# A change to a kernel

A Trainium2 kernel in raw Bass. Each change is traced through the code before it is run; then its result is given, and at the end why.

## The inputs

From the reference program:

~~~python
D_MODEL = 1024
BATCH = 1
SEQ = 512
DEPTH = 2
DEC_BATCH = 8
DEC_SEQ = 1
PAST_LEN = 256
PAGE_SIZE = 128
N_EVEN = (DEPTH + 1) // 2
N_ODD = DEPTH // 2
H_A = 4
DK_A = 64
DV_A = 2 * DK_A
Q_BLOCK = 128
H_B = 4
DK_B = 64
DV_B = 128
MLSTM_CHUNK = 128
GATE_CAP = 15.0
D_RNN = 1280
N_BLK = 5
BW = D_RNN // N_BLK
CONV_W = 4
LRU_C = 8.0
D_FF = -(-8 * D_MODEL // (3 * 256)) * 256
ALPHA = (2.0 * DEPTH) ** 0.25
BETA = (8.0 * DEPTH) ** -0.25
ALIBI_SLOPES = np.array([2.0 ** (-8.0 * (h + 1) / H_A) for h in range(H_A)], np.float32)
EVEN_SIZES = [H_A * 2 * DK_A, H_A * 2 * DK_A, H_A * DV_A, H_B * DK_B, H_B * DK_B, H_B * DV_B, H_B * DV_B, H_B, H_B]
EVEN_SPLITS = np.cumsum(EVEN_SIZES)[:-1].tolist()
P_EVEN = sum(EVEN_SIZES)
D_MIX_EVEN = H_A * DV_A + H_B * DV_B
kernel_name = "hybrid_diffattn_mlstm_rglru_decoder_step"
~~~

The reference program's inputs, by name, type and shape:

~~~text
x_prompt: float32 [1, 512, 1024]
x_sample: float32 [8, 1, 1024]
cache_k: float32 [1, 20, 128, 4, 2, 64]
cache_v: float32 [1, 20, 128, 4, 128]
state_C: float32 [1, 8, 4, 128, 64]
state_n: float32 [1, 8, 4, 64]
state_m: float32 [1, 8, 4]
state_h: float32 [1, 8, 1280]
state_conv: float32 [1, 8, 3, 1280]
page_table: int32 [8, 2]
c_prompt: float32 [1, 1024]
c_sample: float32 [8, 1024]
w_ada: float32 [2, 1024, 6144]
b_ada: float32 [2, 6144]
ln_g: float32 [2, 2, 1024]
ln_b: float32 [2, 2, 1024]
w_in_even: float32 [1, 1024, 3080]
w_out_even: float32 [1, 1024, 1024]
lam: float32 [1, 4, 64]
attn_norm_g: float32 [1, 128]
mlstm_norm_g: float32 [1, 4, 128]
b_i: float32 [1, 4]
b_f: float32 [1, 4]
w_in_odd: float32 [1, 1024, 2560]
w_out_odd: float32 [1, 1280, 1024]
conv_w: float32 [1, 4, 1280]
conv_b: float32 [1, 1280]
w_a: float32 [1, 5, 256, 256]
b_a: float32 [1, 1280]
w_x: float32 [1, 5, 256, 256]
b_x: float32 [1, 1280]
lru_lambda: float32 [1, 1280]
w_ffn_in: float32 [2, 1024, 5632]
w_ffn_out: float32 [2, 2816, 1024]
~~~

## The kernel

This version passes the check below. Parts that the changes do not touch are left out, as marked.

~~~python
from contextlib import ExitStack
import math
import numpy as np
import concourse.bass as bass
from concourse import mybir
F32 = mybir.dt.float32
F32R = mybir.dt.float32r
I32 = mybir.dt.int32
ACT = mybir.ActivationFunctionType
ALU = mybir.AluOpType
AX = mybir.AxisListType
P = 128
D = 1024
KD = D // P
# ... lines 15 to 32 left out
LAM_INIT = 0.2
BIG = 1e30
# ... lines 35 to 41 stand in the diff
def constants():
    c = np.zeros((P, C_END), np.float32)
# ... lines 44 to 55 left out
    for r in range(9):
        for j in range(4):
            c[32 * j + r, C_ADA + r] = 1.0
# ... lines 59 to 64 left out
def plan():
    st, use, order = {}, {}, []
    def one(*keys):
        for key in keys:
            use[key] = one.g
            one.g += 1
    one.g = 0
    def stage(name, n, k, m, uses):
        s = Stage(name, n, k, m, uses)
        s.c0, s.g0 = stage.c, one.g
        stage.c += n
        one.g += n * uses
        st[name] = s
# ... lines 78 to 100 stand in the diff
        if quarter == 0 and 1 <= h <= H:
            one(("mN", h - 1), ("mC", h - 1))
        if s < 16:
            if quarter == 0:
                one(("bc", h))
# ... lines 106 to 118 stand in the diff
    for t in range(8):
        one(("rb", t))
    stage("eout", 4, 8, 256, 2)
    one(("lnm", 0), ("lnq", 0))
    def ffn(l):
        for hf in range(2):
            stage(f"fi{l}{hf}", 11, 8, 256, 2)
            stage(f"fo{l}{hf}", 8, 11, 128, 1)
        one(("lnm", 2 * l + 1), ("lnq", 2 * l + 1))
    ffn(0)
    stage("oinx", 5, 8, 256, 2)
    stage("wax", 5, 4, 256, 4)
    stage("oing", 5, 8, 256, 2)
    one("osA", "osB")
    stage("oout", 8, 10, 128, 1)
    one(("lnm", 2), ("lnq", 2))
    ffn(1)
    one(*[("ty", i) for i in range(4)], "tys")
    return st, use, order
# ... lines 138 to 147 stand in the diff
        for c in range(s.c0, s.c0 + s.n):
            chunk_stage[c] = s
    n_chunks = len(chunk_stage)
    def is_ada(c):
        return chunk_stage[c].name[:3] == "ada"
    split_chunks = [c for c in range(n_chunks) if not is_ada(c)]
    split_index = {c: i for i, c in enumerate(split_chunks)}
    def chunk_last_use(c):
        s = chunk_stage[c]
        return s.g0 + (c - s.c0 + 1) * s.uses - 1
# ... lines 158 to 160 left out
    with ExitStack() as ctx:
# ... lines 162 to 165 left out
        raw = [sb(f"raw{i}", [P, SLOT]) for i in range(NRAW)]
        whi = [sb(f"whi{i}", [P, SLOT], F32R) for i in range(NSPLIT)]
        wlo = [sb(f"wlo{i}", [P, SLOT], F32R) for i in range(NSPLIT)]
        xT = sb("xT", [P, KD, 2, HT])
        cn = sb("cn", [P, C_END])
        modT = [sb(f"modT{l}", [P, 48, 9]) for l in range(2)]
        G9 = sb("G9", [P, 4, KD, 9])
        B9 = sb("B9", [P, 4, KD, 9])
        lnT = sb("lnT", [P, KD, 8])
        lnA = sb("lnA", [P, KD, 8])
        OT = sb("OT", [P, KR, 40])
        sp8 = sb("sp8", [P, 4, KR])
        bT = sb("bT", [P, 101])
# ... lines 179 to 194 left out
        cF = nc.alloc_sbuf_tensor_at("cF", [P, KD, 32], F32, offset=base)
# ... lines 196 to 210 left out
        UH, UL = at("UH", [P, KD, 2, HT], O_U, F32R), at("UL", [P, KD, 2, HT], O_U + 8 * HTB, F32R)
# ... lines 212 to 218 left out
        def am(name, shape, off, dt=F32):
            n = 4
            for x in shape[1:]:
                n *= x
            assert O_M + off + n <= O_L + 12 * HTB, name
            return at(name, shape, O_M + off, dt)
        vtok = am("vtok", [P, 4, 512], 0)
        bkv = am("bkv", [P, 4, 768], 8192)
        stok = am("stok", [P, 2048], 8192)
        rowc = am("rowc", [P, 2, SEQ], 29440)
        acol = am("acol", [P, 4, H], 33536)
        gst = sml[:, 16:24]
        ncT = am("ncT", [P, 1], 33632)
        wl = am("wl", [P, 4], 33664)
        kw = am("kw", [P, 4, DK], 33696)
        Cst = am("Cst", [P, H, DK], 53152)
        nst = am("nst", [P, H, DK], 54176)
        cmB = [am(f"cmB{i}", [P, 2, 512], 36768 + i * 4096) for i in range(2)]
        PTall = am("PT", [P, 1280], 20480)
        Ex = [am("Ex0", [P, 512], 25600), am("Ex1", [P, 512], 34720)]
        pt_off = [0, 512, 896, 1152]
        PT = [PTall[:, pt_off[i]:pt_off[i] + 512 - i * P] for i in range(4)]
        rows = am("rows", [P, 6, 2, HT], 36768)
        ktok = am("ktok", [P, 4, 512], 20480)
        Sb = [at(f"Sb{i}", [P, 2, 512], 8 * HTB + i * 4096) for i in range(2)]
# ... lines 244 to 250 stand in the diff
        stoks = am("stok_split", [P, 2, 1024], 16384, F32R)
        Vp = [at(f"Vp{i}", [P, NPG, 512], 6 * HTB + i * 4096) for i in range(4)]
        Vp += [am(f"Vp{4 + i}", [P, NPG, 512], i * 4096) for i in range(2)]
        Vp += [am(f"Vp{6 + i}", [P, NPG, 512], 16384 + i * 4096) for i in range(2)]
        qbc = am("qbc", [P, NS, 256], 24576)
        rmb = [am(f"rmb{i}", [P, 2, HT], 24576 + i * HTB) for i in range(2)]
        kbc = am("kbc", [P, NS, 256], 33280)
        Cs = am("Cs", [P, NS, 256], 41472)
        O_S = 49664
        Sc = am("Sc", [P, NPG, 64], O_S)
        Pq = am("Pq", [P, 257], O_S + 512)
        s8 = am("s8", [P, 64], O_S + 1568)
        CqS = am("CqS", [P, NS, H], O_S + 1824)
        wTs = am("wTs", [P, 3, 32], O_S + 1952)
        pks = am("pks", [P, NS, 16], O_S + 2336)
        Comb = am("Comb", [P, 32], O_S + 2848)
        sm8 = am("sm8", [P, 96], O_S + 2976)
        np8 = am("np8", [P, 512], O_S + 3360)
        t32 = am("t32", [P, 2, 32], O_S + 5408)
        cfac = am("cfac", [P, 2, 32], O_S + 5664)
        rsS = am("rsS", [P, 8, 2, HS], O_S + 5920)
# ... lines 272 to 294 left out
        raw_loaded = [sem(f"raw_loaded{i}") for i in range(NRAW)]
        hi_done, lo_done = sem("hi_done"), sem("lo_done")
        filled = sem("psum_filled")
        freed = [sem(f"psum_freed{i}") for i in range(NGRP)]
# ... lines 299 to 334 left out
        def ps(g):
            return psum[g % NGRP]
        def wait_filled(eng, g):
            eng.wait_ge(filled, g + 1)
        def free(ins, g):
            ins.then_inc(freed[g % NGRP], 1)
        def chain(eng, s):
            n = [0]
            def link(ins):
                n[0] += 1
                ins.then_inc(s, 1)
                eng.wait_ge(s, n[0])
# ... lines 347 to 356 left out
            return ps(g)[:, :, 0:HT]
# ... lines 358 to 364 stand in the diff
                return a["w_out_even"][0].rearrange("(k p) (c m) -> c p k m", p=P, m=256)
# ... lines 366 to 406 left out
        def raw_free(sp, gc, it=None):
# ... lines 408 to 411 left out
            if is_ada(old):
                t = chunk_stage[old]
                wait_filled(sp, mod_use(t, old - t.c0))
# ... lines 415 to 417 left out
        def _(sp):
            def load(s, c, it=None):
                gc = s.c0 + c
                slot = gc % NRAW
                raw_free(sp, gc, it)
                v = weight_view(s)
                if s.name[:2] == "fi":
                    src = v[bass.ds(c + it * NRAW, 1)].rearrange("a p k g m -> (a p) k g m") if it is not None else v[c]
                    dst = raw[slot][:].rearrange("p (k g m) -> p k g m", k=8, g=2)
                    for g in range(2):
                        sp.dma_start(dst[:, :, g], src[:, :, g]).then_inc(raw_loaded[slot], 16)
                else:
                    src = v[bass.ds(c + it * NRAW, 1)].rearrange("a p k m -> (a p) k m") if it is not None else v[c]
                    dst = raw[slot][:, 0:s.k * s.m].rearrange("p (k m) -> p k m", m=s.m)
                    kh = s.k // 2
                    sp.dma_start(dst[:, 0:kh], src[:, 0:kh]).then_inc(raw_loaded[slot], 16)
                    sp.dma_start(dst[:, kh:], src[:, kh:]).then_inc(raw_loaded[slot], 16)
            sp.dma_start(cn[:], a["consts"]).then_inc(consts_loaded, 16)
            for s in order:
                if s.name == "gate":
                    gc = s.c0
                    raw_free(sp, gc)
                    dst = raw[gc % NRAW][:, 0:64].rearrange("p (k g m) -> p k g m", k=8, g=2)
                    src = a["w_in_even"][0][:, E_COLS:E_COLS + 8].rearrange("(k p) (g m) -> p k g m", p=P, g=2)
                    for g in range(2):
                        sp.dma_start(dst[:, :, g], src[:, :, g]).then_inc(raw_loaded[gc % NRAW], 16)
                    continue
                if s.name == "wax":
                    for b in range(s.n):
                        gc = s.c0 + b
                        raw_free(sp, gc)
                        dst = raw[gc % NRAW][:, 0:1024].rearrange("p (g k m) -> p g k m", g=2, m=256)
                        for g, w in enumerate(("w_a", "w_x")):
                            sp.dma_start(dst[:, g], a[w][0, b].rearrange("(k p) m -> p k m", p=P)).then_inc(raw_loaded[gc % NRAW], 16)
# ... lines 452 to 457 stand in the diff
                    sp.dma_start(xtok[:], a["x_prompt"][0].rearrange("(b p) d -> p b d", p=P)).then_inc(x_loaded, 16)
                bodies = 0 if is_ada(s.c0) else (s.n - peel) // NRAW
                if bodies > 1:
                    with sp.Fori(0, bodies) as it:
                        for c in range(NRAW):
                            load(s, peel + c, it=it)
                    peel += bodies * NRAW
                for c in range(peel, s.n):
                    load(s, c)
                if s.name == "eout":
# ... lines 468 to 475 left out
        def _(pool):
# ... lines 477 to 483 left out
            pool.memset(cF[:], 0.0).then_inc(memset_done, 1)
# ... lines 485 to 587 left out
            for r in range(4):
                ln_sums(r)
                ln_center(r)
                if r == 1:
# ... lines 592 to 607 left out
                    for t in range(KR):
# ... lines 609 to 611 left out
                        else:
                            pool.wait_ge(freed[(s.g0 + t) % NGRP], (s.g0 + t) // NGRP + 1)
# ... lines 614 to 622 left out
        def middle_act(act, link, hi):
# ... lines 624 to 681 left out
            def unit_wT(u):
# ... lines 683 to 685 left out
                if u >= 2:
# ... lines 687 to 693 stand in the diff
                if s_ < 16:
# ... lines 695 to 702 left out
            hi(ada.c0 + ada.n)
            hi(ada.c0 + ada.n + 1)
# ... lines 705 to 708 left out
            nc.scalar.activation(selr[0:NS], cn[0:NS, C_SEL:C_SEL + NS * P], ACT.Identity).then_inc(tok_hi, 1)
# ... lines 710 to 758 left out
        use_gate = st["gate"].g0
        @block.scalar
        def _(act):
            link = chain(act, act_step)
            def hi(c):
                if c >= n_chunks or is_ada(c):
                    return
                s = chunk_stage[c]
                act.wait_ge(raw_loaded[c % NRAW], 32 * (c // NRAW + 1))
                w = split_index[c]
                if w >= NSPLIT:
                    wait_filled(act, chunk_last_use(split_chunks[w - NSPLIT]))
                if s.name == "gate":
                    src = raw[c % NRAW][:, 0:64].rearrange("p (k g m) -> p k g m", k=8, g=2)
                    dst = whi[w % 2][:, 0:1024].rearrange("p (k g m) -> p k g m", k=8, m=32)[:, :, 0:2, 0:4]
                    ins = nc.scalar.activation(dst, src, ACT.Identity)
                else:
                    f = chunk_floats(c)
                    ins = nc.scalar.activation(whi[w % 2][:, 0:f], raw[c % NRAW][:, 0:f], ACT.Identity)
                ins.then_inc(hi_done, 1)
                settled(act, hi_done)
# ... lines 780 to 788 left out
            g = use["tc"]
# ... lines 790 to 797 stand in the diff
                    if r >= 0 and q < 4 and t % 2:
# ... lines 799 to 801 left out
                        nc.scalar.activation(tok(ub[t % 2]), tok(nb[t % 2]), ACT.Identity, scale=G9[:, q, t, 0:1],
                                             bias=B9[:, q, t, 0:1]).then_inc(ut_ready, 1)
# ... lines 804 to 808 left out
                    if r >= 0:
                        act.wait_ge(n_ready, 8 * r + t + 1)
                        lt = lnT if r == 3 else lnA
# ... lines 812 to 825 left out
            def ffn(l):
                for hf in range(2):
                    s = st[f"fi{l}{hf}"]
                    for c in range(s.n):
                        k = (2 * l + hf) * KH + c
                        g = s.g0 + 2 * c
# ... lines 832 to 917 left out
            for t in range(KR):
# ... lines 919 to 925 left out
                if t == 5:
                    hi(s.c0 + 2)
# ... lines 928 to 935 left out
            hi(s.c0 + 3)
            for t in range(KR):
                if t >= 4 and t % 2 == 0:
                    hi(s.c0 + t // 2 + 2)
                g = s.g0 + t
# ... lines 941 to 954 left out
            for c in range(s.n):
                if c >= 1:
                    squares(2, c - 1)
                hi(s.c0 + c + 2)
            squares(2, KD - 1)
            ln_sqrt(2)
# ... lines 961 to 967 stand in the diff
            v.tensor_scalar(sml[0:4, 8:9], bgi[0:4, 0:1], 1.0 / 15.0, None, ALU.mult).then_inc(dve_q, 1)
# ... lines 969 to 982 left out
            one_row = ones[0:4, 0:1].broadcast_to([4, HALF])
# ... lines 984 to 992 left out
                                 rowc[0:4, 0].rearrange("p (a b) -> p a b", a=2), ALU.add))
# ... lines 994 to 1004 stand in the diff
            dve.wait_ge(freed[g % NGRP], g // NGRP + 1)
# ... lines 1006 to 1011 left out
            def scores(u):
# ... lines 1013 to 1017 left out
                dist = cn[:, C_DIST + 512 - n:C_DIST + 512].unsqueeze(1).broadcast_to([P, 2, n])
# ... lines 1019 to 1050 left out
            def state_keys(h):
# ... lines 1052 to 1054 left out
                v.tensor_tensor(kw[:], bkv[:, :, 512 + h * DK:512 + (h + 1) * DK],
                                wl[:].unsqueeze(2).broadcast_to([P, 4, DK]), ALU.mult).then_inc(pt_ready, 1)
                settled(dve, pt_ready)
            def head_end(h):
# ... lines 1059 to 1071 left out
                dve.wait_ge(freed[g % NGRP], g // NGRP + 1)
                v.memset(sml[:, 10:11], 0.0).then_inc(for_pe, 1)
# ... lines 1074 to 1084 stand in the diff
                    head_end(h - 1)
                if s_ >= 2:
                    outputs(s_ - 2)
                if s_ < 16:
# ... lines 1089 to 1105 stand in the diff
                free(v.tensor_copy(stok[0:NS, i * 1024:(i + 1) * 1024], ps(g)[0:NS].rearrange("p a b -> p (a b)")), g)
# ... lines 1107 to 1113 stand in the diff
                            stoks[0:NS, 0].bitcast(F32).rearrange("p (a c) -> p a c", a=2), ALU.subtract).then_inc(tok_lo, 1)
            settled(dve, tok_lo)
            for b in range(NS):
# ... lines 1117 to 1120 left out
                free(v.tensor_tensor(Kp[b % 2][:], Kp[b % 2][:], ps(g)[:, 0:1, :].broadcast_to([P, NPG, 512]), ALU.mult), g)
# ... lines 1122 to 1131 left out
            sel8 = cn[0:NS, C_SEL:C_SEL + 1024].rearrange("p (b m) -> p b m", b=8)
            link(v.tensor_tensor(s8[0:NS, 0:64].rearrange("p (b r) -> p b r", b=8), sel8[:, :, 0:8],
                                 sm8[0:NS, 40:48].unsqueeze(1).broadcast_to([NS, 8, 8]), ALU.mult))
            v.scalar_tensor_tensor(Comb[0:64], cn[0:64, C_COMB + 32:C_COMB + 64], neglam[0:64, 0:1],
                                   cn[0:64, C_COMB:C_COMB + 32], ALU.mult, ALU.add).then_inc(for_pe, 1)
# ... lines 1137 to 1140 left out
            free(v.scalar_tensor_tensor(Pq[0:64, 0:256], cn[0:64, C_DROW:C_DROW + 256], cn[0:64, C_SLOPE:C_SLOPE + 1],
# ... lines 1142 to 1249 left out
        def _(dve):
            link = chain(dve, dve_step)
            v = nc.vector
            def lo(c):
                if c >= n_chunks or is_ada(c):
                    return
                s = chunk_stage[c]
                w = split_index[c]
                dve.wait_ge(hi_done, w + 1)
                if s.name == "gate":
                    src = raw[c % NRAW][:, 0:64].rearrange("p (k g m) -> p k g m", k=8, g=2)
                    vh = whi[w % 2][:, 0:1024].rearrange("p (k g m) -> p k g m", k=8, m=32)[:, :, 0:2, 0:4]
                    vl = wlo[w % 2][:, 0:1024].rearrange("p (k g m) -> p k g m", k=8, m=32)[:, :, 0:2, 0:4]
                    ins = v.tensor_tensor(vl, src, vh.bitcast(F32), ALU.subtract)
                else:
                    f = chunk_floats(c)
                    ins = v.tensor_tensor(wlo[w % 2][:, 0:f], raw[c % NRAW][:, 0:f], whi[w % 2][:, 0:f].bitcast(F32),
                                          ALU.subtract)
                ins.then_inc(lo_done, 1)
                dve.wait_ge(lo_done, w + 1)
# ... lines 1270 to 1275 left out
            def setup_dve():
# ... lines 1277 to 1287 left out
                link(v.tensor_copy(lnT[:], rv[:, :, 8:16]))
# ... lines 1289 to 1295 left out
            def decay_and_lambda():
# ... lines 1297 to 1310 left out
                link(v.tensor_scalar(sp8[:, 3], sp8[:, 0], -8.0, None, ALU.mult))
# ... lines 1312 to 1354 stand in the diff
                    dve.wait_ge(uhi_ready, 8 * q + t + 1)
                    v.tensor_tensor(UL[:, t], ub[t % 2][:], UH[:, t].bitcast(F32), ALU.subtract).then_inc(ulo_ready, 1)
                    settled(dve, ulo_ready)
                for t in range(KD):
# ... lines 1359 to 1370 left out
                    link(v.tensor_tensor(stmp[:], smpl(n), G9[:, q, t, 1:9].rearrange("p (a b) -> p a b", a=2), ALU.mult))
                    if r < 0 or t % 2 == 0:
                        v.tensor_scalar(tok(ub[t % 2]), tok(n), G9[:, q, t, 0:1], B9[:, q, t, 0:1], ALU.mult, ALU.add)
                    v.tensor_tensor(smpl(ub[t % 2]), stmp[:], B9[:, q, t, 1:9].rearrange("p (a b) -> p a b", a=2),
# ... lines 1375 to 1378 left out
                if q < 4:
                    low(KD - 1)
                if r < 0:
                    link(v.tensor_scalar(xT[:], xT[:], ALPHA, None, ALU.mult))
            def residual(r, t, g, last):
                gt = modT[r // 2][:, (3 * (r % 2) + 2) * 8 + t]
                x = xT[:, t]
                wait_filled(dve, g)
                link(v.tensor_tensor(stmp[:], ps(g)[:, :, HALF:HT], gt[:, 1:9].rearrange("p (a b) -> p a b", a=2), ALU.mult))
                free(v.scalar_tensor_tensor(tok(x), ps(g)[:, :, 0:HALF], gt[:, 0:1], tok(x), ALU.mult, ALU.add), g)
# ... lines 1389 to 1415 left out
            def ffn(l):
                for hf in range(2):
                    s = st[f"fi{l}{hf}"]
                    for c in range(s.n):
# ... lines 1420 to 1428 left out
                        if c < s.n - 1:
                            lo(s.c0 + c + 2)
# ... lines 1431 to 1433 left out
                    lo(s.c0 + s.n + 1)
                    s = st[f"fo{l}{hf}"]
                    for c in range(s.n):
                        residual(2 * l + 1, c, s.g0 + c, hf == 1)
                        if hf == 0 or c < s.n - 1:
                            lo(s.c0 + c + 2)
# ... lines 1440 to 1443 left out
            for c in range(s.n):
                for m in range(2):
                    t, g = 2 * c + m, s.g0 + 2 * c + m
# ... lines 1447 to 1453 left out
                lo(s.c0 + c + 2)
            lo(st["gate"].c0 + 2)
            g = use["lam"]
# ... lines 1457 to 1463 stand in the diff
                    residual(0, 2 * c + m, s.g0 + 2 * c + m, True)
                if c < s.n - 1:
                    lo(s.c0 + c + 2)
# ... lines 1467 to 1470 left out
            def per_tile(col, n=NS):
                return OT[:, :, col:col + 1].broadcast_to([P, KR, n])
# ... lines 1473 to 1477 left out
            for c in range(s.n):
                for m in range(2):
                    t = 2 * c + m
                    g = s.g0 + t
# ... lines 1482 to 1492 left out
                lo(s.c0 + c + 2)
# ... lines 1494 to 1496 left out
            for b in range(st["wax"].n):
                lo(st["wax"].c0 + b + 2)
# ... lines 1499 to 1526 left out
            for t in range(KR):
                if t == 7:
                    lo(s.c0 + 6)
# ... lines 1530 to 1543 left out
            for c in range(s.n):
                residual(2, c, s.g0 + c, True)
                if c < s.n - 1:
                    lo(s.c0 + c + 2)
# ... lines 1548 to 1562 left out
            g = use["tys"]
# ... lines 1564 to 1570 stand in the diff
            begin(use["lam"])
# ... lines 1572 to 1587 stand in the diff
                for i in range(4):
                    T.transpose(ps(g)[:, 0, i * P:(i + 1) * P], blk(16 + i, tb), ident)
# ... lines 1590 to 1598 stand in the diff
            for tb in range(4):
                ins = T.transpose(ps(g)[:, 0, 4 * tb:4 * tb + 4], rows[0:4, 4, tb // 2, (tb % 2) * P:(tb % 2 + 1) * P], ident[0:4, 0:4])
            done(ins)
            g = use["gs"]
            begin(g)
            T.transpose(ps(g)[0:NS, 0, 0:4], rows[0:4, 5, 0, 0:8], ident[0:4, 0:4])
            done(T.transpose(ps(g)[0:NS, 0, 4:8], rows[0:4, 5, 0, 8:16], ident[0:4, 0:4]))
            def head_rows(h):
                g = use[("bc", h)]
                begin(g)
                sel = cn[0:4, C_SEL + h * P:C_SEL + (h + 1) * P]
                for j in range(2):
                    ins = T.matmul(ps(g)[:, j], sel, rowc[0:4, j], start=True, stop=True)
                done(ins)
            def head_scores(h, s_):
                p0 = 64 * (h % 2)
                g = use[("mS", h, s_)]
                begin(g)
# ... lines 1617 to 1621 left out
                done(ins)
            def head_sums(h):
                g = use[("mN", h)]
                begin(g)
# ... lines 1626 to 1646 left out
            def scores(u):
                h, i = u // 4, u % 4
                g = use[("S", u)]
                begin(g)
# ... lines 1651 to 1656 left out
                done(ins)
            def transposes(u):
                g = use[("T", u)]
                begin(g)
# ... lines 1661 to 1663 left out
                done(ins)
            def pv(u):
                h, i = u // 4, u % 4
                g = use[("PV", u)]
                begin(g)
                gt = use[("T", u)]
                pe.wait_ge(freed[gt % NGRP], gt // NGRP + 1)
# ... lines 1671 to 1673 left out
                done(ins)
            scores(0)
            for s_ in range(STEPS):
# ... lines 1677 to 1679 left out
                if s_ < 16:
                    if quarter == 0:
                        head_rows(h)
# ... lines 1683 to 1695 stand in the diff
                begin(g)
                for i, t in enumerate(tiles):
                    ins = T.transpose(ps(g)[0:NS, i // 4, (i % 4) * P:(i % 4 + 1) * P], smp[:, t], ident)
                done(ins)
            pe.wait_ge(for_store, 5)
            pe.wait_ge(tok_lo, 1)
            for b in range(NS):
                g = use[("qb", b)]
                begin(g)
# ... lines 1705 to 1708 left out
                done(ins)
            g = use["rms"]
            begin(g)
            for t in range(8):
                pe.wait_ge(rm_sq, t + 1)
                for hf in range(2):
                    ins = T.matmul(ps(g)[0:8, hf, 0:HALF], cn[:, C_SELV + 8 * t:C_SELV + 8 * t + 8], rsq[t % 2][:, hf, 0:HALF],
# ... lines 1716 to 1718 left out
            done(ins)
            g = use["st"]
            begin(g)
# ... lines 1722 to 1724 left out
            done(T.matmul(ps(g)[0:64, 1, 0:1], s8[0:NS, 0:64], ones[0:NS, 0:1], start=True, stop=True))
            g = use["wT"]
            begin(g)
# ... lines 1728 to 1734 left out
            for b in range(NS):
                pe.wait_ge(past_v[b], 32)
                for h in range(H):
                    for pg in range(NPG):
                        col = 4 * b + h
# ... lines 1740 to 1767 left out
        def _(pe):
            T = nc.tensor
            def begin(g, it=None, per=0):
                if g >= NGRP:
                    pe.wait_ge(freed[g % NGRP], g // NGRP if it is None else g // NGRP + it * per)
            def done(ins):
                ins.then_inc(filled, 1)
            def products(s, c, xh, xl, it=None):
                w = split_index[s.c0 + c]
                pe.wait_ge(lo_done, w + 1 if it is None else w + 1 + it * NRAW)
# ... lines 1778 to 1789 left out
            def gemm(name, xh, xl, ready, n_ready):
                s = st[name]
                slot = split_index[s.c0] % 2
# ... lines 1793 to 1795 left out
                for k in range(s.k):
                    pe.wait_ge(ready, n_ready + k + 1)
                    for m in range(s.uses):
                        g = s.g0 + m
                        wc = slice(k * s.m + m * P, k * s.m + (m + 1) * P)
                        for w, x in ((whi, xh), (whi, xl), (wlo, xh)):
                            for hf in range(2):
                                ins = T.matmul(ps(g)[:, hf, 0:HT], w[slot][:, wc], x[:, k, hf],
                                               start=(k == 0 and w is whi and x is xh), stop=(k == s.k - 1 and w is wlo))
                        if k == s.k - 1:
                            done(ins)
                bodies = (s.n - 1) // NRAW
                c0 = 1
                if bodies > 1:
                    with pe.Fori(0, bodies) as it:
                        for c in range(c0, c0 + NRAW):
                            products(s, c, xh, xl, it)
                    c0 += bodies * NRAW
# ... lines 1814 to 1822 left out
            begin(use["tc"])
            done(rows_to_cols(use["tc"], CR, 9, KD))
            begin(use["tb"])
            rows_to_cols(use["tb"], BR, 96, 1)
            done(rows_to_cols(use["tb"], NR, 5, 1, 96))
            def setup_pe():
                pe.wait_ge(x_loaded, 16)
                for tb in range(4):
                    g = use[("tx", tb)]
                    begin(g)
                    for k in range(KD):
                        ins = T.transpose(ps(g)[:].rearrange("p a (b c) -> p (a b) c", c=P)[:, k],
                                          xtok[:, tb, k * P:(k + 1) * P], ident)
                    done(ins)
                pe.wait_ge(small_loaded, 16 * N_SMALL)
                begin(use["ra"])
# ... lines 1839 to 1881 stand in the diff
                for key, acc, _, _, n in both:
                    g = use[(key, r)]
                    begin(g)
# ... lines 1885 to 1887 left out
                for key, _, last, ready, _ in both:
# ... lines 1889 to 1892 left out
                    done(ins)
# ... lines 1894 to 1902 left out
            for b in range(s.n):
# ... lines 1904 to 1906 left out
                for r in range(4):
                    g = s.g0 + 4 * b + r
                    begin(g)
                    for k in range(2):
                        w0 = (r // 2) * 512 + k * 256 + (r % 2) * P
                        wc = slice(w0, w0 + P)
                        for wt, x in ((whi, XH), (whi, XL), (wlo, XH)):
                            for hf in range(2):
                                ins = T.matmul(ps(g)[:, hf, 0:HT], wt[w % 2][:, wc], x[:, 2 * b + k, hf],
                                               start=(k == 0 and wt is whi and x is XH), stop=(k == 1 and wt is wlo))
# ... lines 1917 to 1957 left out
    arrays, ins = {}, {}
# ... lines 1959 to 1961 left out
        ins[name] = nc.dram_tensor(f"in_{name}", arr.shape, mybir.dt.from_np(arr.dtype), kind="ExternalInput").ap()
# ... lines 1963 to 1966 left out
~~~

## The check

Each version is built for the chip and then run in the instruction-level simulator with its race detector on. The run must end, and the outputs must be finite and agree with the reference within bounds. A version can fail by a data race, a semaphore race, a deadlock, NaN or inf, wrong values, a read of memory that it has not written, or a refusal by the build. The simulator fills memory that was never written with NaN and refuses most reads of bytes that still belong to an earlier tile.

## Change 1, to the kernel above

~~~diff
--- before.py
+++ after.py
@@ -35,7 +35,7 @@
 EPS = 1e-5
 NRAW, NSPLIT, NGRP = 4, 2, 4
 SLOT = 2048
-STEPS, ADA_EARLY = 18, 6
+STEPS, NA, NB, NB_EARLY = 18, 8, 20, 4
 C_ID, C_MASK, C_DIST, C_SEL, C_COMB, C_SLOPE, C_DROW, C_ADA = 0, 128, 640, 1152, 2176, 2240, 2241, 2498
 C_SELV = 2507
 C_END = 2571
@@ -78,23 +78,18 @@
         order.append(s)
     stage.c = 0
     one("tc", "tb")
-    stage("ada0", 24, 8, 256, 2)
+    stage("ada0", NA, 8, 256, 2)
     one(*[("tx", i) for i in range(4)], "ra", "to")
     stage("ein", 12, 8, 256, 2)
     stage("gate", 1, 8, 128, 1)
     one("lam")
-    stage("ada1", 24, 8, 256, 0)
-    def mod(c):
-        one(("mod", c))
-        if c >= 1:
-            one(("sel", c - 1))
+    stage("adaB", 2 * NB, 8, 256, 0)
     for i in range(4):
-        one(("kv", i))
-        mod(i)
+        one(("kv", i), ("mod", i))
+        if i >= 1:
+            one(("sel", i - 1))
     for i in range(4):
         one(("bkv", i))
-        if i < ADA_EARLY - 4:
-            mod(4 + i)
     one("acol", "gs", ("S", 0))
     for s in range(STEPS):
         h, quarter = s // 4, s % 4
@@ -106,13 +101,15 @@
             one(("mS", h, quarter))
         if s >= 2:
             one(("PV", s - 2))
-        one(("mod", ADA_EARLY + s))
+        if NB_EARLY + s < NB:
+            one(("mod", NB_EARLY + s))
         if s < 15:
             one(("S", s + 1))
         if 1 <= s < 17:
             one(("T", s - 1))
-        one(("sel", ADA_EARLY + s - 1))
-    one(("sel", 23), "stokA", "stokB")
+        if NB_EARLY + s <= NB:
+            one(("sel", NB_EARLY + s - 1))
+    one("stokA", "stokB")
     for b in range(NS):
         one(("qb", b))
     one("rms", "st", "wT", "pvs", "pk", "rmsS")
@@ -138,10 +135,8 @@
 def trunk(nc, a, o):
     st, use, order = plan()
     def mod_use(s, c):
-        return use[("mod", c)] if s.name == "ada1" else s.g0 + (2 * c - 1 if c else 0)
+        return use[("mod", c // 2)] if s.name == "adaB" else s.g0 + (2 * c - 1 if c else 0)
     def sel_use(s, c):
-        if s.name == "ada1":
-            return use[("sel", c)]
         return s.g0 + (2 * c + 2 if c < s.n - 1 else 2 * c + 1)
     chunk_stage = {}
     for s in order:
@@ -244,7 +239,7 @@
         Wb = [am(f"Wb{i}", [P, 512], 44960 + i * 2048) for i in range(2)]
         wTb = [am(f"wTb{i}", [P, 512], 49056 + i * 2048) for i in range(2)]
         st8 = [am(f"st8{i}", [P, 8], 55200 + i * 32) for i in range(2)]
-        modrow = am("modrow", [P, 2, 256], 56192)
+        modrow = am("modrow", [P, 512], 56192)
         rsq = [at(f"rsq{i}", [P, 2, HT], (4 + i) * HTB) for i in range(2)]
         selr = at("selr", [P, NS * P], 6 * HTB + 4 * 4096, F32R)
         Kp = [am(f"Kp{i}", [P, NPG, 512], i * 4096) for i in range(2)]
@@ -358,7 +353,9 @@
         def weight_view(s):
             n = s.name
             if n[:3] == "ada":
-                return a["w_ada"][int(n[3])].rearrange("(k p) (c m) -> c p k m", p=P, m=256)
+                both = [a["w_ada"][l].rearrange("(k p) (c m) -> c p k m", p=P, m=256) for l in range(2)]
+                first = 0 if n == "ada0" else NA
+                return [both[c // 24][c % 24] for c in range(first, first + s.n)]
             if n == "ein":
                 return a["w_in_even"][0][:, 0:E_COLS].rearrange("(k p) (c m) -> c p k m", p=P, m=256)
             if n == "eout":
@@ -452,6 +449,8 @@
                     continue
                 turn = s.c0 > 0 and is_ada(s.c0 - 1) != is_ada(s.c0)
                 peel = min(s.n, NRAW) if s.c0 == 0 or turn else 0
+                if is_ada(s.c0) and s.c0 > 0:
+                    peel = s.n
                 for c in range(peel):
                     load(s, c)
                 if s.c0 == 0:
@@ -687,7 +686,7 @@
                     wait_filled(act, use[("PV", u - 2)])
                 free(nc.scalar.activation(wTb[u % 2][:, 0:n], ps(g)[:, 0, 0:n], ACT.Identity), g)
                 act.wait_ge(freed[g % NGRP], g // NGRP + 1)
-            ada = st["ada1"]
+            ada = st["adaB"]
             act.wait_ge(for_store, 1)
             for s_ in range(STEPS):
                 h, quarter = s_ // 4, s_ % 4
@@ -790,8 +789,8 @@
             wait_filled(act, g)
             free(nc.scalar.activation(cF[:, :, 0:9], ps(g)[:, 0, 0:72].rearrange("p (k c) -> p k c", c=9), ACT.Identity), g)
             act.wait_ge(freed[g % NGRP], g // NGRP + 1)
-            hi(24)
-            hi(25)
+            hi(NA)
+            hi(NA + 1)
             def split_u(q):
                 r = q - 1
                 for t in range(KD):
@@ -961,7 +960,7 @@
             split_u(3)
             ffn(1)
             split_u(4)
-        def middle_dve(dve, link, lo, modulation_rows, select, modulation_sums):
+        def middle_dve(dve, link, lo, pair_rows, pair_select, scale_and_shift, gate_plus_one):
             v = nc.vector
             v.tensor_copy(smp[:, 0:20].rearrange("p t (a b) -> p t a b", a=2), proj[:, 0:20, :, HALF:HT]).then_inc(for_pe, 1)
             settled(dve, for_pe)
@@ -994,11 +993,10 @@
             link(v.tensor_copy(rows[0:4, 5, 0, 0:8].rearrange("p (a b) -> p a b", a=2), smpl(rows[0:4, 0])))
             v.tensor_copy(rows[0:4, 5, 0, 8:16].rearrange("p (a b) -> p a b", a=2), smpl(x_f)).then_inc(for_pe, 1)
             settled(dve, for_pe)
-            ada = st["ada1"]
-            for c in range(ADA_EARLY):
-                modulation_rows(ada, c)
-                if c >= 1:
-                    select(ada, c - 1)
+            for d in range(NB_EARLY):
+                pair_rows(d)
+                if d >= 1:
+                    pair_select(d - 1)
             g = use["acol"]
             wait_filled(dve, g)
             free(v.tensor_copy(acol[:], ps(g)[:, 0, 0:16].rearrange("p (a b) -> p a b", a=4)), g)
@@ -1074,11 +1072,11 @@
                 settled(dve, for_pe)
             for s_ in range(STEPS):
                 h, quarter = s_ // 4, s_ % 4
-                c = ADA_EARLY + s_
+                d = NB_EARLY + s_
                 if s_ < 16:
                     scores(s_)
-                if s_ >= 1:
-                    select(ada, c - 2)
+                if 1 <= s_ and d - 2 < NB:
+                    pair_select(d - 2)
                 if 1 <= s_ < 17:
                     weights(s_ - 1)
                 if quarter == 0 and 1 <= h <= H:
@@ -1089,17 +1087,16 @@
                     decayed(s_)
                     if quarter == 3:
                         state_keys(h)
-                modulation_rows(ada, c)
-            lo(ada.c0 + ada.n)
-            lo(ada.c0 + ada.n + 1)
+                if d < NB:
+                    pair_rows(d)
+            lo(st["eout"].c0)
+            lo(st["eout"].c0 + 1)
             v.memset(sml[:, 10:11], 0.0).then_inc(for_store, 1)
             settled(dve, for_store)
             v.memset(sml[:, 10:11], 0.0).then_inc(region_q, 1)
             settled(dve, region_q)
             v.memset(sml[:, 10:11], 0.0).then_inc(for_store, 1)
             settled(dve, for_store)
-            select(ada, 22)
-            select(ada, 23)
             for i, key in enumerate(("stokA", "stokB")):
                 g = use[key]
                 wait_filled(dve, g)
@@ -1107,7 +1104,12 @@
                 dve.wait_ge(freed[g % NGRP], g // NGRP + 1)
                 v.memset(sml[:, 10:11], 0.0).then_inc(for_store, 1)
                 settled(dve, for_store)
-            modulation_sums(1)
+            gate_plus_one(0, 0)
+            scale_and_shift(1)
+            gate_plus_one(0, 1)
+            for j in range(2):
+                scale_and_shift(2 + j)
+                gate_plus_one(1, j)
             dve.wait_ge(tok_hi, 2)
             v.tensor_tensor(stoks[0:NS, 1].rearrange("p (a c) -> p a c", a=2),
                             stok[0:NS].rearrange("p (a c) -> p a c", c=512)[:, 0:4:3],
@@ -1312,43 +1314,58 @@
                 link(v.tensor_tensor(lamr[0:1, 260:261], lamr[0:1, 259:260], lamr[0:1, 258:259], ALU.subtract))
                 v.tensor_scalar(neglr[0:1], lamr[0:1, 260:261], -LAM_INIT, None, ALU.add).then_inc(for_pe, 1)
                 settled(dve, for_pe)
-            def select(s, c):
+            def select(c):
+                s = st["ada0"]
                 g = sel_use(s, c)
-                l = int(s.name[3])
                 wait_filled(dve, g)
-                b = bT[:, l * 48 + 2 * c:l * 48 + 2 * c + 2].unsqueeze(2).broadcast_to([P, 2, 9])
-                free(v.tensor_tensor(modT[l][:, 2 * c:2 * c + 2], ps(g)[:, 0, 0:18].rearrange("p (r c) -> p r c", c=9),
+                b = bT[:, 2 * c:2 * c + 2].unsqueeze(2).broadcast_to([P, 2, 9])
+                free(v.tensor_tensor(modT[0][:, 2 * c:2 * c + 2], ps(g)[:, 0, 0:18].rearrange("p (r c) -> p r c", c=9),
                                      b, ALU.add), g)
                 dve.wait_ge(freed[g % NGRP], g // NGRP + 1)
-            def modulation_rows(s, c):
-                g = mod_use(s, c)
+            def modulation_rows(c):
+                g = mod_use(st["ada0"], c)
                 wait_filled(dve, g)
-                free(v.tensor_copy(modrow[:, c % 2], ps(g)[:, 0, 0:256]), g)
-                dve.wait_ge(freed[g % NGRP], g // NGRP + 1)
-            def modulation_sums(l):
-                for j in range(2):
-                    q = 2 * l + j
-                    r = q - 1
-                    sc, sh, gt = (modT[l][:, (3 * j + i) * 8:(3 * j + i + 1) * 8] for i in (1, 0, 2))
-                    link(v.tensor_scalar(G9[:, q], sc, 1.0, None, ALU.add))
-                    link(v.tensor_scalar(gt, gt, 1.0, None, ALU.add))
-                    if r < 0:
-                        link(v.tensor_copy(B9[:, q], sh))
-                    else:
-                        lb = lnT[:, :, 4 + r:5 + r].broadcast_to([P, KD, 9])
-                        lg = lnT[:, :, r:r + 1].broadcast_to([P, KD, 9])
-                        link(v.tensor_tensor(B9[:, q], G9[:, q], lb, ALU.mult))
-                        link(v.tensor_tensor(B9[:, q], B9[:, q], sh, ALU.add))
-                        link(v.tensor_tensor(G9[:, q], G9[:, q], lg, ALU.mult))
-            for c in range(24):
-                modulation_rows(st["ada0"], c)
+                free(v.tensor_copy(modrow[:, (c % 2) * 256:(c % 2 + 1) * 256], ps(g)[:, 0, 0:256]), g)
+                dve.wait_ge(freed[g % NGRP], g // NGRP + 1)
+            def pair_rows(d):
+                g = use[("mod", d)]
+                wait_filled(dve, g)
+                free(v.tensor_copy(modrow[:], ps(g)[:, 0]), g)
+                dve.wait_ge(freed[g % NGRP], g // NGRP + 1)
+            def pair_select(d):
+                g = use[("sel", d)]
+                l, c = (NA + 2 * d) // 24, (NA + 2 * d) % 24
+                wait_filled(dve, g)
+                b = bT[:, l * 48 + 2 * c:l * 48 + 2 * c + 4].unsqueeze(2).broadcast_to([P, 4, 9])
+                free(v.tensor_tensor(modT[l][:, 2 * c:2 * c + 4], ps(g)[:, 0, 0:36].rearrange("p (r c) -> p r c", c=9),
+                                     b, ALU.add), g)
+                dve.wait_ge(freed[g % NGRP], g // NGRP + 1)
+            def part(q, i):
+                l, j = q // 2, q % 2
+                return modT[l][:, (3 * j + i) * 8:(3 * j + i + 1) * 8]
+            def gate_plus_one(l, j):
+                gt = part(2 * l + j, 2)
+                link(v.tensor_scalar(gt, gt, 1.0, None, ALU.add))
+            def scale_and_shift(q):
+                r = q - 1
+                link(v.tensor_scalar(G9[:, q], part(q, 1), 1.0, None, ALU.add))
+                if r < 0:
+                    link(v.tensor_copy(B9[:, q], part(q, 0)))
+                else:
+                    lb = lnT[:, :, 4 + r:5 + r].broadcast_to([P, KD, 9])
+                    lg = lnT[:, :, r:r + 1].broadcast_to([P, KD, 9])
+                    link(v.tensor_tensor(B9[:, q], G9[:, q], lb, ALU.mult))
+                    link(v.tensor_tensor(B9[:, q], B9[:, q], part(q, 0), ALU.add))
+                    link(v.tensor_tensor(G9[:, q], G9[:, q], lg, ALU.mult))
+            for c in range(NA):
+                modulation_rows(c)
                 if c >= 1:
-                    select(st["ada0"], c - 1)
-            select(st["ada0"], 23)
-            lo(24)
-            lo(25)
+                    select(c - 1)
+            select(NA - 1)
+            lo(NA)
+            lo(NA + 1)
             setup_dve()
-            modulation_sums(0)
+            scale_and_shift(0)
             def make_u(q):
                 r = q - 1
                 def low(t):
@@ -1457,7 +1474,7 @@
             wait_filled(dve, g)
             free(v.tensor_copy(neglam[:], ps(g)[:, 0, 0:1]), g)
             dve.wait_ge(freed[g % NGRP], g // NGRP + 1)
-            middle_dve(dve, link, lo, modulation_rows, select, modulation_sums)
+            middle_dve(dve, link, lo, pair_rows, pair_select, scale_and_shift, gate_plus_one)
             s = st["eout"]
             for c in range(s.n):
                 for m in range(2):
@@ -1564,7 +1581,7 @@
             wait_filled(dve, g)
             v.tensor_copy(ysamp[0:NS], ps(g)[0:NS].rearrange("p a b -> p (a b)")).then_inc(out_ready, 1)
             settled(dve, out_ready)
-        def middle_pe(pe, begin, done, mod_products, mod_select):
+        def middle_pe(pe, begin, done, pair_products, pair_select):
             T = nc.tensor
             def blk(t, tb, lo_=0, hi_=P):
                 return proj[lo_:hi_, t, tb // 2, (tb % 2) * P:(tb % 2 + 1) * P]
@@ -1572,16 +1589,15 @@
             pe.wait_ge(for_pe, 1)
             done(T.matmul(ps(use["lam"])[:, 0, 0:1], ones[0:1, :], neglr[0:1], start=True, stop=True))
             pe.wait_ge(evac, 24)
-            ada = st["ada1"]
             for tb in range(4):
                 g = use[("kv", tb)]
                 begin(g)
                 for i in range(8):
                     ins = T.transpose(ps(g)[:, i // 4, (i % 4) * P:(i % 4 + 1) * P], blk(4 + i, tb), ident)
                 done(ins)
-                mod_products(ada, tb)
+                pair_products(tb)
                 if tb >= 1:
-                    mod_select(ada, tb - 1)
+                    pair_select(tb - 1)
             for tb in range(4):
                 g = use[("bkv", tb)]
                 begin(g)
@@ -1590,9 +1606,6 @@
                 for i in range(2):
                     ins = T.transpose(ps(g)[:, 1, i * P:(i + 1) * P], blk(14 + i, tb), ident)
                 done(ins)
-                if tb < ADA_EARLY - 4:
-                    mod_products(ada, 4 + tb)
-                    mod_select(ada, 3 + tb)
             pe.wait_ge(for_pe, 3)
             g = use["acol"]
             begin(g)
@@ -1683,13 +1696,14 @@
                     head_scores(h, quarter)
                 if s_ >= 2:
                     pv(s_ - 2)
-                mod_products(ada, ADA_EARLY + s_)
+                if NB_EARLY + s_ < NB:
+                    pair_products(NB_EARLY + s_)
                 if s_ < 15:
                     scores(s_ + 1)
                 if 1 <= s_ < 17:
                     transposes(s_ - 1)
-                mod_select(ada, ADA_EARLY + s_ - 1)
-            mod_select(ada, 23)
+                if NB_EARLY + s_ <= NB:
+                    pair_select(NB_EARLY + s_ - 1)
             pe.wait_ge(for_store, 3)
             for key, tiles in (("stokA", list(range(8))), ("stokB", [8, 9, 10, 11, 12, 13, 14, 15])):
                 g = use[key]
@@ -1839,43 +1853,55 @@
                 done(rows_to_cols(use["ra"], RA, 16, KD))
                 begin(use["to"])
                 done(rows_to_cols(use["to"], RO, 40, KR))
-            def mod_products(s, c, it=None):
-                gc = s.c0 + c
-                slot = gc % NRAW
-                landed_ = 32 * (gc // NRAW + 1)
-                pe.wait_ge(raw_loaded[slot], landed_ if it is None else landed_ + it * 32)
-                g = mod_use(s, c)
-                begin(g, it, 2)
+            def packed(g, slot, col):
                 for k in range(KD):
                     j = 32 * (k % 4)
-                    ins = T.matmul(ps(g)[j:j + 32, 0, 0:256], cF[:, k], raw[slot][:, k * 256:(k + 1) * 256],
+                    ins = T.matmul(ps(g)[j:j + 32, 0, col:col + 256], cF[:, k], raw[slot][:, k * 256:(k + 1) * 256],
                                    start=(k < 4), stop=(k >= 4))
+                return ins
+            def mod_products(c):
+                pe.wait_ge(raw_loaded[c % NRAW], 32 * (c // NRAW + 1))
+                g = mod_use(st["ada0"], c)
+                begin(g)
+                done(packed(g, c % NRAW, 0))
+            def mod_select(c):
+                g = sel_use(st["ada0"], c)
+                begin(g)
+                gm = mod_use(st["ada0"], c)
+                pe.wait_ge(freed[gm % NGRP], gm // NGRP + 1)
+                for k in range(2):
+                    col = (c % 2) * 256 + k * P
+                    ins = T.matmul(ps(g)[:, 0, k * 9:(k + 1) * 9], modrow[:, col:col + P], cn[:, C_ADA:C_ADA + 9],
+                                   start=True, stop=True)
                 done(ins)
-            def mod_select(s, c, it=None):
-                g = sel_use(s, c)
-                begin(g, it, 2)
-                gm = mod_use(s, c)
-                pe.wait_ge(freed[gm % NGRP], gm // NGRP + 1 if it is None else gm // NGRP + 1 + it * 2)
-                for k in range(2):
-                    ins = T.matmul(ps(g)[:, 0, k * 9:(k + 1) * 9], modrow[:, c % 2, k * P:(k + 1) * P],
-                                   cn[:, C_ADA:C_ADA + 9], start=True, stop=True)
+            def pair_products(d):
+                g = use[("mod", d)]
+                begin(g)
+                for e in range(2):
+                    gc = st["adaB"].c0 + 2 * d + e
+                    pe.wait_ge(raw_loaded[gc % NRAW], 32 * (gc // NRAW + 1))
+                    ins = packed(g, gc % NRAW, 256 * e)
+                done(ins)
+            def pair_select(d):
+                g = use[("sel", d)]
+                begin(g)
+                gm = use[("mod", d)]
+                pe.wait_ge(freed[gm % NGRP], gm // NGRP + 1)
+                for k in range(4):
+                    ins = T.matmul(ps(g)[:, 0, k * 9:(k + 1) * 9], modrow[:, k * P:(k + 1) * P], cn[:, C_ADA:C_ADA + 9],
+                                   start=True, stop=True)
                 done(ins)
             g = use["tc"]
             pe.wait_ge(freed[g % NGRP], g // NGRP + 1)
-            s = st["ada0"]
-            for c in range(NRAW):
-                mod_products(s, c)
+            for c in range(NA):
+                mod_products(c)
                 if c >= 1:
-                    mod_select(s, c - 1)
-            with pe.Fori(0, s.n // NRAW - 1) as it:
-                for c in range(NRAW, 2 * NRAW):
-                    mod_products(s, c, it)
-                    mod_select(s, c - 1, it)
-            mod_select(s, s.n - 1)
+                    mod_select(c - 1)
+            mod_select(NA - 1)
             setup_pe()
             gemm("ein", UH, UL, ulo_ready, 0)
             products(st["gate"], 0, UH, UL)
-            middle_pe(pe, begin, done, mod_products, mod_select)
+            middle_pe(pe, begin, done, pair_products, pair_select)
             gemm("eout", MH, ML, mix_lo, 0)
             def ln_sums(r):
                 both = (("lnm", accS, xT[:, KD - 1], z_ready, 13), ("lnq", accQ, sqb[(KD - 1) % 2], sq_ready, 14))
~~~

### Trace

1. The hunks in order.
 - Constants: `ADA_EARLY` goes; `NA, NB, NB_EARLY = 8, 20, 4` come.
 - `plan()`: `ada0` has 8 chunks, `adaB` has 40 with 0 uses. There are 20 `mod`/`sel` keys, made in the kv loop and in the steps.
 - `mod_use`: `adaB` maps chunk c to pair c//2; `sel_use` loses its `ada1` branch.
 - `modrow` goes from `[P, 2, 256]` to `[P, 512]` at offset 56192.
 - `weight_view` returns a list of 8 or 40 views.
 - SP peels all of `adaB`.
 - ACT: `st["adaB"]`, `hi(NA)`, `hi(NA + 1)`.
 - DVE middle: `pair_rows`, `pair_select`, the eout `lo` calls, and later modulation sums.
 - DVE setup: functions split, loop over 8 chunks, `scale_and_shift(0)`.
 - PE: `packed`, per-chunk and per-pair products and selects, the Fori removed.

2. Chunk numbering. `ada0` is 0..7, `ein` 8..19, `gate` 20, `adaB` 21..60, `eout` 61..64. The total of 48 ada chunks is kept, so eout onward is unmoved. Raw slots: ein starts at 8 % 4 = 0, gate at 0, adaB at 1. Split indices stay ein 0..11, gate 12, eout 13. `hi(8)` waits `raw_loaded[0]` for 32*(8//4+1) = 96, and the loads of chunks 0, 4 and 8 give 3*32. This agrees.

3. Loads. For `ada0`, peel = 4, bodies = 0, and chunks 4..7 follow. For `adaB`, `peel = s.n` loads all 40 with `it` None, so `v[c]` on a Python list is legal. Views: first = 8, c runs 8..47, and `both[c // 24][c % 24]` gives layer 0 chunks 8..23, then layer 1 chunks 0..23. For `ein`, `turn` is true, peel = 4, and the two bodies start at chunk 12, whose predecessor 8 is not ada. The inner wait lines of `raw_free` are partly left out; the printed one, `wait_filled(sp, mod_use(t, old - t.c0))`, waits for the whole pair's completion, which covers both chunks.

4. PSUM numbering. `tc`, `tb` are 0, 1. ada0 g0 = 2 with 16 uses: PE order mod0 = 2, mod1 = 3, sel0 = 4, ..., mod7 = 15, sel6 = 16, sel7 = 17. Then tx 18..21, ra 22, to 23, ein 24..47, gate 48, lam 49. Next kv0 50, mod0 51, kv1 52, mod1 53, sel0 54, kv2 55, mod2 56, sel1 57, kv3 58, mod3 59, sel2 60, bkv 61..64. PE's loop issues `pair_products(tb)` and then `pair_select(tb - 1)`, the same order. In the steps, mod 4+s exists for s = 0..15 and sel 3+s for s = 0..16, so sel runs 3..19. DVE takes `pair_select(d - 2)` = s+2 for s = 1..17, which is 3..19. Every `mod` and `sel` use is freed once, and no count is missing.

5. Do two packed chunks in one bank disturb each other? Chunk e = 0 writes columns 0:256 in four quadrants with start for k < 4 and ends at k = 7. Chunk e = 1 writes 256:512, and its start clears bits over the bank and quadrant. By the Trainium skill's page "PSUM — Partial Sum Buffer", `first_mm` clears bits and not data. The first chunk has finished accumulating in PE order, so its sums survive. 512 fp32 is exactly one 2 KiB bank. This holds.

6. Setup phase `modrow`, per chunk. `modulation_rows(c)` writes half c % 2, and `mod_select(c)` reads half c % 2. Writing chunk 2 needs filled(mod2), g = 5, issued after sel0, g = 4. In-order matmul completion, stated for TensorE in the skill's page "TensorE: Matmul & The Clock Gate", makes sel0's reads finished. The double half is what gives this distance.

7. Does the pair phase have the same distance? `pair_rows(d)` is `free(v.tensor_copy(modrow[:], ps(g)[:, 0]), g)` after `wait_filled(dve, g)`. It writes all 512 columns every time: there is one buffer only, 2048 bytes. `pair_select(d)` on PE reads `modrow[:, k * P:(k + 1) * P]` for k = 0..3, the same whole buffer.
 First trips on DVE: `pair_rows(0)` waits filled >= 52, copies pair 0, frees g 51. `pair_rows(1)` waits filled >= 54, then copies pair 1 over `modrow`. Only after that does `pair_select(0)` wait filled >= 55.
 First trips on PE: products 0 (filled 52), kv1 (53), products 1 (54), then `pair_select(0)`, g = 54. That waits `begin` for the free of g 50 and the free of gm = 51, both of which may come before DVE's second copy. It then reads `modrow`, wanting pair 0.
 DVE's second copy is released by filled = 54, the increment that comes just before sel0's matmuls. Nothing makes the copy wait for sel0 to finish, and no wait makes sel0's read come before or after that copy: sel0 waits for mod0's free, not mod1's.

8. Could another wait separate them? `begin(54)` waits `freed[2]` for use 50. The free of mod1, g 53, is first needed by `begin` of 57, or by sel1's `gm` wait, both after sel0. DVE's only wait is on `filled`. `settled` and `link` order DVE against itself. So the write of pair 1 and the read of pair 0 are unordered.

9. A middle trip, s = 5. PE issues products 9, S 6, T 4, then select 8. DVE at the end of step 5 runs `pair_rows(9)`, released by filled of mod 9, which comes before select 8. Its next `pair_select(8)` is in step 6. The last case, pair 19 at s = 15 against select 18, has the same shape. DVE's other step work may delay the copy in time, but it supplies no completion of select 8.

10. Remaining places. `scale_and_shift(0)` needs modT[0] columns 0..15, which are ada0 chunks 0..7 at two columns each: covered. Layer 0's gate (16..23) and q = 1 columns come from pairs 0..7, and `gate_plus_one(0, 0)`, `scale_and_shift(1)` run after all selects and before the eout residual. q = 2 and 3 follow by j. Each gate gets its +1 once. `lo(61)` and `lo(62)` match ACT's `hi(ada.c0 + ada.n)`. The bytes of `modrow` are unchanged, 56192..58240. No refusal or deadlock shows.

11. Weighing. Numbering, loads, PSUM uses and the moved sums hold. The fault is the single `modrow` for pairs while the order stays "rows d, then select d - 1". The write-after-read pair is unordered from d = 1 on, on every schedule, and would also corrupt modulation values where the copy wins. The race detector should meet it first, in the kv loop. The forecast is a data race on SBUF between VectorE's copy and TensorE's selection matmul.

Verdict before the run: it fails with a data race (chance of passing: 3 in 100).

### Result

The version failed with a data race.

~~~text
RaceCondition: Single-core race (core 0)
WRITE(modrow_101) without proper synchronization with prior op READ(modrow_101) which is PE instruction #1390, but this WRITE is only synchronized with PE instructions through #1389.
Prior Instruction I-8284 :  PE Matmult wait:S[psum_freed3]>=13 out=[dt.float32@ps2_set:[[1024, 128], [1, 9]]] in=[dt.float32@cn_set+2498:[[2571, 128], [1, 9]], dt.float32@modrow_101_set:[[512, 128], [1, 128]]] start_tensor_calc=True stop_tensor_calc=True tile_size=(128, 128) tile_position=(0, 0) 
Current Instruction I-4411 : DVE TensorCopy wait:S[psum_filled]>=54 out=[dt.float32@modrow_101_set:[[512, 128], [1, 512]]] in=[dt.float32@ps1_set:[[1024, 128], [1, 512]]]  update:S[psum_freed1]++1
~~~

## Trying a fix

Step 7 found this fault. The prior READ, PE #1390 with its wait `psum_freed3` >= 13, is `pair_select(0)` after the free of use 51. The current WRITE, waiting `psum_filled` >= 54, is `pair_rows(1)`. It needs the completion of select `d - 1`, at every pair.

~~~diff
--- before.py
+++ after.py
@@ -1331,4 +1331,6 @@
                 g = use[("mod", d)]
                 wait_filled(dve, g)
+                if d >= 1:
+                    wait_filled(dve, use[("sel", d - 1)])
                 free(v.tensor_copy(modrow[:], ps(g)[:, 0]), g)
                 dve.wait_ge(freed[g % NGRP], g // NGRP + 1)
~~~

The copy of pair d now follows the last matmul of select d - 1, for d = 1 to 19, in both loops; no bytes or counts change. The risk is a deadlock. Select d - 1 needs the free of mod d - 1, which an earlier `pair_rows` gives, and in the steps S, T and the select need banks that the printed DVE order seems to free before `pair_rows(d)`. Left-out lines for bc and mS leave some doubt, as does a second fault behind the race. Chance of passing: 87 in 100.

The patched version passed the check.

The run confirms that a wait for select `d - 1` ends the race; the patched version was not run on a chip. It cures the fault and keeps the pairs, but gives up the copy's overlap with that select and the PE work before it. The cause says "at every pair": `pair_rows(0)` has no earlier pair select and needs none. The forecast left bc and mS in doubt over left-out lines; the check met no deadlock there.

## Why change 1 failed

A buffer that another engine reads may be overwritten only after that engine's last read of the old values has completed. The rule comes from the message and the code. The kernel before the change wrote `modrow[:, c % 2]`: copy c went to the other half from the one that select c - 1 reads, and select c - 2 was already consumed. The Trainium skill's page "Trainium Architecture — The Big Picture" calls unsynchronised concurrent access to the same memory a real hazard, so a chip could select pair 1's values as pair 0's (not run).

The trace in hindsight. Step 7 decided it, and step 8 closed it by finding no other wait; both hold. In the steps, PE's select 3 + s comes after the products of pair 4 + s, whose `filled` releases the copy, and DVE takes that select one step later, as step 9 counted. Step 3 rested partly on the left-out lines of `raw_free`, and step 9 on the unprinted bodies of the other DVE helpers. The patched version differs from the failing one by a single wait, so its pass supports the views, bank packing and moved sums that steps 3, 5 and 10 closed.

To carry over. When a change leaves fewer copies of a buffer, as when two alternating halves become one, check that some wait orders each write after the completion of the previous reader, since a wait on the writer's own new input can be met before that read is complete.
